# A change to a kernel

A Trainium2 kernel in raw Bass. Each change is traced through the code before it is run; then its result is given, and at the end why.

## The inputs

From the reference program:

~~~python
D_MODEL = 1024
BATCH = 1
SEQ = 256
DEPTH = 2
HEAD_DIM = 64
ATTN_WIDTH = D_MODEL
N_Q_HEADS = ATTN_WIDTH // HEAD_DIM
N_KV_HEADS = N_Q_HEADS // 4
Q_PER_KV = N_Q_HEADS // N_KV_HEADS
KV_WIDTH = N_KV_HEADS * HEAD_DIM
WINDOW = 128
ATTN_BLOCK = 128
D_INNER = D_MODEL
SSM_HEAD_DIM = 64
N_SSM_HEADS = D_INNER // SSM_HEAD_DIM
N_SSM_GROUPS = 2
SSM_HEADS_PER_GROUP = N_SSM_HEADS // N_SSM_GROUPS
D_STATE = 128
CONV_WIDTH = 4
CHUNK = 128
CONV_CH = D_INNER + 2 * N_SSM_GROUPS * D_STATE
MIX_WIDTH = ATTN_WIDTH + D_INNER
IN_SPLITS = tuple(int(s) for s in np.cumsum([ATTN_WIDTH, KV_WIDTH, KV_WIDTH, ATTN_WIDTH, D_INNER, CONV_CH]))
IN_WIDTH = IN_SPLITS[-1] + N_SSM_HEADS
DEEPNORM_ALPHA = (2.0 * DEPTH) ** 0.25
DEEPNORM_BETA = (8.0 * DEPTH) ** -0.25
LN_EPS = 1e-5
RMS_EPS = 1e-5
DEPTH_2 = 1
GRID_W = 64
EPS = 1e-6
D_CONV = 1024
CONV_WIDTH_2 = 3
N_HEADS = 8
N_KV_HEADS_2 = 2
HEAD_DIM_2 = 128
AXIS_DIM = HEAD_DIM_2 // 2
ROPE_THETA = 10000.0
Q_BLOCK = 128
def setup_inputs(seed=0):
    out = dict(first_inputs(seed))
    for name, value in second_inputs(seed + 1).items():
        if name != "x":
            out[name + "_2"] = value
    for name, value in third_inputs(seed + 2).items():
        if name != "x":
            out[name + "_3"] = value
    return out
def setup_inputs(seed=0):
    import zlib
    import numpy as np
    out = dict(_drawn_inputs(seed))
    spreads = {}
    factors = {'conv_b': 3.544,
     'ssm_norm_w': 3.882,
     'sinks': 4.005,
     'q_norm_g_2': 8.0,
     'k_norm_g_2': 8.0,
     'b_ada_3': 7.264,
     'norm_w_3': 7.271,
     'q_lora_norm_w_3': 8.0,
     'kv_lora_norm_w_3': 8.0,
     'w_uq_3': 3.139,
     'qn_nope_a_3': 8.0,
     'qn_rope_a_3': 8.0,
     'kn_nope_a_3': 8.0,
     'kn_rope_a_3': 8.0,
     'qn_b_3': 8.0,
     'kn_b_3': 8.0}
    for name, (base, spread) in spreads.items():
        noise = np.random.default_rng([zlib.crc32(name.encode()), seed]).standard_normal(out[name].shape)
        drawn = base * np.exp(spread * noise) if base else spread * noise
        out[name] = __import__('jax').numpy.asarray(drawn.astype(out[name].dtype))
    for name, factor in factors.items():
        out[name] = (out[name] * factor).astype(out[name].dtype)
    return out
~~~

## The kernel

This version passes the check below. Parts that the changes do not touch are left out, as marked.

~~~python
import concourse.bass as bass
from concourse import mybir
from contextlib import ExitStack
F32 = mybir.dt.float32
I32 = mybir.dt.int32
ALU = mybir.AluOpType
ACT = mybir.ActivationFunctionType
AX = mybir.AxisListType
NEG = -1.0e30
BLOCKS = (1, 2, 3)
class Queue:
    def __init__(self, name, sem):
        self.name, self.sem, self.n, self.items, self.seen = name, sem, 0, [], {}
# ... lines 14 to 22 left out
    def __call__(self, f, *a, after=(), inc=True, **k):
        self.items.append((self._waits(after), f, a, k, [(self.sem, 1)] if inc else []))
# ... lines 25 to 27 left out
    def seq(self, f, *a, after=(), **k):
        return self(f, *a, after=[self.last(), after], **k)
    def dma(self, f, *a, sem, after=(), **k):
        sem[1] += 16
        self.items.append((self._waits(after), f, a, k, [(sem[0], 16)]))
        return (sem[0], sem[1])
    def raw(self, f, after=()):
        self.items.append((self._waits(after), f, None, None, []))
    def branch(self, flag, limit, sub, after=()):
        self.items.append((self._waits(after), None, (flag, limit, sub), None, None))
    def last(self):
        return (self.sem, self.n)
# ... lines 40 to 63 left out
def program(nc, x, w_in, conv_w, conv_b, dt_bias, a_log, d_skip, ssm_norm_w, sinks, w_out, ln_g, ln_b,
# ... lines 65 to 71 left out
    with ctx:
        def sb(name, shape, dt=F32):
            return ctx.enter_context(nc.sbuf_tensor(name, shape, dt))
        def sem(name):
            return ctx.enter_context(nc.semaphore(name))
        def bank(i):
            return ctx.enter_context(nc.psum_tensor(f"bank{i}", [128, 512], F32))
        P = [bank(i) for i in range(8)]
        pfree = [[] for _ in range(8)]
        T = Queue("T", sem("s_t"))
        V = Queue("V", sem("s_v"))
        S = Queue("S", sem("s_s"))
        G = Queue("G", sem("s_g"))
        L = Queue("L", sem("s_l"))
        ve, se, ge, te, le = nc.vector, nc.scalar, nc.gpsimd, nc.tensor, nc.sync
        NR = 6
        ring = sb("ring", [128, NR, 4096])
        rsem = [[sem(f"s_r{i}"), 0] for i in range(NR)]
        rfree = [[] for _ in range(NR)]
        rat = [0]
        AR = 22848
        arena = sb("arena", [128, AR])
        def ar(off, *dims):
            n = 1
            for d in dims:
                n *= d
            assert off + n <= AR, (off, n)
            v = arena[:, off:off + n]
            if len(dims) == 2:
                v = v.rearrange("p (a b) -> p a b", b=dims[1])
            if len(dims) == 3:
                v = v.rearrange("p (a b c) -> p a b c", b=dims[1], c=dims[2])
            return v
        def now():
            return [q.last() for q in (T, V, S, G)]
        def load(srcs, width=512, kc=8):
            i = rat[0] % NR
            rat[0] += 1
            v = ring[:, i, 0:kc * width].rearrange("p (c n) -> p c n", n=width)
            tok = None
            for mk, src in srcs:
                tok = L.dma(le.dma_start, mk(v), src, sem=rsem[i], after=rfree[i])
            return i, v, tok
        def whole(v):
            return v
        h = sb("h", [128, 2, 1024])
        ident = sb("ident", [128, 128])
        tri = sb("tri", [128, 128])
        tris = sb("tris", [128, 128])
        ntri = sb("ntri", [128, 128])
        ones = sb("ones", [128, 128])
# ... lines 123 to 128 stand in the diff
        lsem = [sem("s_ln"), 0]
        gsem = [sem("s_gd"), 0]
        G(ge.memset, ident[:, :], 0.0)
        G(ge.memset, ones[:, :], 1.0)
        t_ones = G.last()
        G.seq(ge.affine_select, out=ident[:, :], in_=ident[:, :], compare_op=ALU.not_equal, fill=1.0,
              base=0, pattern=[[-1, 128]], channel_multiplier=1)
        G(ge.affine_select, out=tri[:, :], in_=ones[:, :], compare_op=ALU.is_ge, fill=0.0,
          base=0, pattern=[[1, 128]], channel_multiplier=-1)
        G(ge.affine_select, out=tris[:, :], in_=ones[:, :], compare_op=ALU.is_gt, fill=0.0,
          base=0, pattern=[[1, 128]], channel_multiplier=-1)
        t_const = G.seq(ge.tensor_scalar, ntri[:, :], tri[:, :], -1.0, 0.0, ALU.mult, ALU.add)
        t_h = L.dma(le.dma_start, h[:, :, :], x[0].rearrange("(t p) d -> p t d", p=128), sem=csem)
        t_h = [t_h]
        PK1, PK2, PK3 = (0, 132), 264, 560
        for ly in range(2):
            L.dma(le.dma_start, prm[:, PK1[ly]:PK1[ly] + 132], pk1[ly], sem=psem)
        L.dma(le.dma_start, prm[:, PK2:PK2 + 296], pk2, sem=psem)
        L.dma(le.dma_start, prm[:, PK3:PK3 + 381], pk3, sem=psem)
        t_prm = L.dma(le.dma_start, posi[:, :], pos3, sem=psem)
        def bcast(src, n):
            return bass.AP(tensor=src.tensor, offset=src.offset, ap=[[0, 128], [1, n]])
        def transpose_group(pairs, b, after):
            tok = None
            for n, (o, src) in enumerate(pairs):
                k, m = src.shape[0], src.shape[-1]
                tok = T(te.transpose, P[b][0:m, o:o + k], src, ident[0:k, 0:k],
                        after=[after, pfree[b], t_const] if n == 0 else (), inc=n == len(pairs) - 1)
            return tok
        def mm(out_, lhsT, rhs, k, nk, after=(), inc=None):
            return T(te.matmul, out_, lhsT, rhs, start=k == 0, stop=k == nk - 1, after=after,
                     inc=(k == nk - 1) if inc is None else inc)
        def to_T(src, dst, after, scale=None, bias=None, strided=False, banks=(0, 1, 2, 3), ts=(0, 1)):
            toks = []
            for t in ts:
                for j in range(2):
                    b = banks[(2 * t + j) % len(banks)]
                    prs = []
                    for i in range(4):
                        c = 4 * j + i
                        prs.append((128 * i, src[:, t, c:1024:8] if strided else src[:, t, c * 128:(c + 1) * 128]))
                    tk = transpose_group(prs, b, after[t])
                    dv, cols = dst[:, 4 * j:4 * j + 4, 128 * t:128 * t + 128], slice(128 * t, 128 * t + 128)
                    if scale is None:
                        pv = P[b][:, :].rearrange("p (a n) -> p a n", a=4)
                        tk = [S(se.copy, dv, pv, after=tk) if j else V(ve.tensor_copy, dv, pv, after=tk)]
                    else:
                        for i in range(4):
                            c = 4 * j + i
                            sc_, pi = scale[:, c:c + 1], P[b][:, 128 * i:128 * i + 128]
                            if j:
                                kw = {} if bias is None else {"bias": bias[:, c:c + 1]}
                                t2 = S(se.activation, dst[:, c, cols], pi, ACT.Identity, scale=sc_, after=tk, **kw)
                            elif bias is None:
                                t2 = V(ve.tensor_scalar, dst[:, c, cols], pi, sc_, None, ALU.mult, after=tk)
                            else:
                                t2 = V(ve.tensor_scalar, dst[:, c, cols], pi, sc_, bias[:, c:c + 1], ALU.mult, ALU.add,
                                       after=tk)
                        tk = [t2]
                    pfree[b] = tk
                    toks += tk
            return toks
        nb = [0, 8]
        def next_bank(lo=0, n=8):
            b = lo + nb[0] % min(n, nb[1])
            nb[0] += 1
            return b
        def g_feat(srcT, wtile, cols, evac, after, kc=8, lo=0, n=8):
# ... lines 197 to 211 left out
        def g_tok(srcT, wtile, n_cols, evac, after, kc=8, lo=0, n=8, off=0, free=True, ts=(0, 1)):
# ... lines 213 to 224 left out
        def run(gen):
            for _ in gen:
                pass
# ... lines 228 to 245 left out
        def copy_out(dst, src, after, scale=None):
            ebal[0] += 1
            if ebal[0] % 2:
                if scale is None:
                    return S(se.copy, dst, src, after=after)
                return S(se.mul, dst, src, scale, after=after)
            if scale is None:
                return V(ve.tensor_copy, dst, src, after=after)
            return V(ve.tensor_scalar, dst, src, scale, None, ALU.mult, after=after)
        tfree = [[], []]
        tat = [0]
        def silu_out(dst, src, after):
# ... lines 258 to 261 left out
            b = S(se.activation, tmp[:, i, 0:n], src, ACT.Tanh, scale=0.5, after=[after, tfree[i]])
# ... lines 263 to 269 left out
        def log1p_exp_neg_abs(dst, xin, w1, w2, after):
# ... lines 271 to 278 left out
            for k in (13, 11, 9, 7, 5, 3, 1):
                V.seq(ve.tensor_tensor, dst, dst, w2, ALU.mult)
                V.seq(ve.tensor_scalar, dst, dst, 2.0 / k, None, ALU.add)
# ... lines 282 to 287 stand in the diff
            hT = ar(0, 8, 256)
            qT = ar(2048, 8, 256)
            ssmT = qT
# ... lines 291 to 301 left out
            pT = ar(19520, 2, 512)
# ... lines 303 to 306 left out
            distm = sb("distm", [128, 256])
            G(ge.iota, distm[:, 0:256], pattern=[[-1, 256]], base=128, channel_multiplier=1,
              allow_small_or_imprecise_dtypes=True)
            G.seq(ge.affine_select, out=distm[:, 0:256], in_=distm[:, 0:256], compare_op=ALU.is_ge,
                  fill=1.0e30, base=128, pattern=[[-1, 256]], channel_multiplier=1)
            t_dist = G.seq(ge.affine_select, out=distm[:, 0:256], in_=distm[:, 0:256], compare_op=ALU.is_gt,
                           fill=1.0e30, base=0, pattern=[[1, 256]], channel_multiplier=-1)
            for ly in range(2):
                start = now()
                C_W, C_B, C_DT, C_A, C_D, C_N, C_S = (PK1[ly] + o for o in (0, 48, 60, 76, 92, 108, 116))
                wv = w_in[ly].rearrange("(c p) n -> p c n", p=128)
                def wt(o, n=512):
                    return load([(whole, wv[:, :, o:o + n])], n)
                t_hT = to_T(h, hT, [[t_h[0], start, t_prm], ()], ts=(0,))
                zpad = V(ve.memset, xb[:, :, 0:3], 0.0, after=start)
                V(ve.tensor_scalar, prm[:, C_B:C_B + 12], prm[:, C_B:C_B + 12], 0.5, None, ALU.mult, after=t_prm)
                t_cb = V.last()
                t_ea = S(se.activation, prm[:, C_A:C_A + 16], prm[:, C_A:C_A + 16], ACT.Exp, after=t_prm)
# ... lines 325 to 341 left out
                def ev_dt(ps, t, tk):
                    return V(ve.tensor_tensor, dtr[:, t, :], ps, prm[:, C_DT:C_DT + 16], ALU.add, after=[tk, t_prm])
# ... lines 344 to 348 left out
                def projections(sides):
                    w_dt, w_kv = wt(5120, 16), wt(1024)
                    for t in range(2):
                        if t:
                            t_hT.extend(to_T(h, hT, [(), t_h[-1]], ts=(1,)))
                        yield from g_tok(hT, w_dt, 16, ev_dt, t_hT, ts=(t,), free=t == 1)
                        yield from g_tok(hT, w_kv, 256,
                                         lambda ps, t, tk: keep(t_v, copy_out(vt[:, t, :], ps, tk)), t_hT,
                                         off=256, free=False, ts=(t,))
                    yield from g_feat(hT, w_kv, [sl(0), sl(1)],
                                      lambda ps, i, tk: keep(t_q, copy_out(kT[:, i, :], ps, tk)), t_hT)
                    for kp in range(2):
                        yield from g_feat(hT, wt(512 * kp), pairs,
                                          lambda ps, i, tk: keep(t_q, copy_out(qT[:, 4 * kp + i, :], ps, tk, 0.125)),
                                          t_hT)
                    def gate(g):
                        yield from g_feat(hT, wt(1536 + 512 * g), pairs,
                                          lambda ps, i, tk: keep(t_za, silu_out(zaT[:, 4 * g + i, :], ps, tk)), t_hT)
                    att = [attention(), 2]
                    sides.append(att)
                    yield from gate(0)
                    yield from gate(1)
                    for g in (2, 0, 1):
                        yield from g_feat(hT, wt(3584 + 512 * g), [sl(f) for f in range(4)],
                                          lambda ps, i, tk: conv(4 * g + i, (ps, tk)), t_hT)
                    sides.append([ssm(), 1])
                    for g in range(2):
                        yield from g_tok(hT, wt(2560 + 512 * g), 512,
                                         lambda ps, t, tk: keep(t_zs, silu_out(zs[:, t, 512 * g:512 * g + 512], ps, tk)),
                                         t_hT)
                    while att in sides:
                        yield
                    yield from out_attn()
                wo = w_out[ly]
                wo_a, wo_s = [], []
                ob = {(t, n): 4 + 2 * t + n for t in range(2) for n in range(2)}
                def out_attn():
                    nb[1] = 4
                    tl["sc"] = T.last()
                    G.dma(ge.dma_start, lng, bcast(ln_g[ly], 1024), sem=lsem, after=[tl["sc"], tl["att"]])
                    tl["ln"] = G.dma(ge.dma_start, lnb, bcast(ln_b[ly], 1024), sem=lsem)
                    for n in range(2):
                        ns = slice(512 * n, 512 * n + 512)
                        wo_a.append(load([(lambda v, a=a, kp=kp: v[64 * a:64 * a + 64, 4 * kp:4 * kp + 4, :],
                                           wo[0:1024, ns].rearrange("(k a g d) n -> k a d g n", k=2, a=2, g=4)[kp, a])
                                          for a in range(2) for kp in range(2)]))
                    for n in range(2):
                        ns = slice(512 * n, 512 * n + 512)
                        wo_s.append(load([(whole, wo[1024:2048, ns].rearrange("(c p) n -> p c n", p=128))]))
                    for n in range(2):
                        for t in range(2):
                            b = ob[t, n]
                            for c in range(8):
                                m = mm(P[b][:, :], zaT[:, c, 128 * t:128 * t + 128], wo_a[n][1][:, c, :], c, 16,
                                       after=[wo_a[n][2], tl["att"], pfree[b]] if c == 0 else (), inc=c == 7)
                                if c == 3:
# ... lines 405 to 410 stand in the diff
                    batches = [(qb, kp) for qb in range(2) for kp in range(2)]
                    yield from scores(0, batches[0], [], probs)
                    yield from scores(1, batches[1], [], probs)
                    while len(t_za) < 4:
                        yield
                    for i, bt in enumerate(batches):
                        m = yield from values(i, bt, probs, pT_free)
                        if i + 2 < 4:
                            yield from scores(i + 2, batches[i + 2], m, probs)
                        elif i == 2:
                            tl["sc2"] = m
                    tl["att"] = V.last()
                def scores(n, bt, sc_free, probs):
# ... lines 424 to 428 left out
                    for g2 in range(2):
                        bs = (next_bank(), next_bank())
                        for gi in range(2):
                            for a in range(2):
                                g = 2 * g2 + gi
                                m = mm(P[bs[a]][:, 256 * gi:256 * gi + nk],
                                       qT[64 * a:64 * a + 64, 4 * kp + g, qb * 128:qb * 128 + 128],
                                       kT[64 * a:64 * a + 64, kp, 0:nk], 0, 1, after=[t_q, pfree[bs[a]]])
                        for gi in range(2):
                            for a in range(2):
                                g = 2 * g2 + gi
                                slope = 2.0 ** (-8.0 * (8 * kp + 4 * a + g + 1) / 16)
                                v = V(ve.scalar_tensor_tensor, sc[:, 2 * g + a, 0:nk], distm[:, k0:256], -slope,
                                      P[bs[a]][:, 256 * gi:256 * gi + nk], ALU.mult, ALU.add,
                                      after=[m, t_dist, sc_free])
                        pfree[bs[0]] = pfree[bs[1]] = [v]
                        yield
                    V(ve.tensor_copy, sc[:, :, nk:nk + 1].rearrange("p (g a) b -> p g (a b)", a=2),
                      prm[:, C_S + 8 * kp:C_S + 8 * kp + 8].rearrange("p (a g) -> p g a", a=2), after=t_prm)
                    V.seq(ve.tensor_reduce, mx, sc[:, :, 0:nk + 1], AX.X, ALU.max)
                    v = V.seq(ve.tensor_scalar, mx, mx, -1.0, None, ALU.mult)
                    for i in range(8):
                        s = S(se.activation, sc[:, i, 0:nk + 1], sc[:, i, 0:nk + 1], ACT.Exp,
                              bias=mx[:, i:i + 1], accum_out=sume[:, i:i + 1], after=v)
# ... lines 453 to 640 left out
                def layer_norm(t, toks):
# ... lines 642 to 649 left out
                    rsqrt(rs[:, t:t + 1], rs[:, t:t + 1], 1.0, 1e-5, V.last())
                    V.seq(ve.tensor_scalar, h[:, t, :], h[:, t, :], mv[:, t, 0:1], rs[:, t:t + 1],
                          ALU.subtract, ALU.mult)
                    V.seq(ve.tensor_tensor, h[:, t, :], h[:, t, :], lng, ALU.mult, after=tl["ln"])
                    t_h.append(V.seq(ve.tensor_tensor, h[:, t, :], h[:, t, :], lnb, ALU.add))
                done = out_ssm(0)
                tl["sT", 1] = to_T(y, ssmT, [(), tl[1]], scale=prm[:, C_N:C_N + 8], ts=(1,))
# ... lines 657 to 659 left out
        if 1 in BLOCKS:
# ... lines 661 to 675 left out
        def norm_scale(src, dst, mul, eps, after, junk):
            ss = sm[:, 0:2]
            for t in range(2):
                s = S(se.activation, junk[:, t, :], src[:, t, :], ACT.Square, accum_out=ss[:, t:t + 1], after=after)
            v = rsqrt(ss, ss, mul, eps, [s, V.last()])
            return [V(ve.tensor_scalar, dst[:, t, :], src[:, t, :], ss[:, t:t + 1], None, ALU.mult, after=[v, s])
                    for t in range(2)]
# ... lines 683 to 688 stand in the diff
            ccp = ar(2048, 8, 258)
            zT = ar(4112, 8, 256)
            qk = ar(6160, 2, 1280)
# ... lines 692 to 695 left out
            pT = ar(17936, 2, 512)
            sc = ar(15888, 8, 256)
            qr = ar(15888, 2, 1280)
            oT = ar(6160, 8, 256)
            mg = ar(18960, 8, 256)
            sq = ar(18960, 10, 128)
# ... lines 702 to 709 stand in the diff
                return load([(whole, (wv if w is None else w)[:, :, o:o + n])], n)
            v = norm_scale(h, un, 1.0 / 1024, 1e-6, [t_h, start], zT.rearrange("p a b -> p (a b)").rearrange("p (t n) -> p t n", t=2))
            t_u = to_T(un, uT, v, scale=prm[:, C_1:C_1 + 8])
# ... lines 713 to 721 left out
            for g in range(2):
                proj_tok(uT, wt(3072 + 512 * g), 512, ev_qk(512 * g, 512), t_u)
            w_kv = wt(4096)
            proj_tok(uT, w_kv, 256, ev_qk(1024, 256), t_u, free=False)
            t_v = []
            proj_tok(uT, w_kv, 256, lambda ps, t, tk: t_v.append(copy_out(vt[:, t, :], ps, tk)) or t_v[-1], t_u, off=256)
            t_cc, t_z, t_g, t_mg, t_qr, t_o = {}, [], [], [], [], []
            wc = w_conv_out_2[0].rearrange("(c p) n -> p c n", p=128)
            def conv_branch():
                def cols():
                    return [sl(f) for f in range(4)]
                for g in range(2):
# ... lines 734 to 736 left out
                    yield from g_feat(uT, wt(1024 + 512 * g), cols(), ev_cc, t_u)
                for o, dst in ((4608, gcT), (5632, gaT)):
                    for g in range(2):
                        def ev_g(ps, i, tk):
                            t_g.append(S(se.activation, dst[:, 4 * g + i, :], ps, ACT.Tanh, scale=0.5, after=tk))
                            return t_g[-1]
                        yield from g_feat(uT, wt(o + 512 * g), cols(), ev_g, t_u)
                for g in range(2):
                    def ev_cx(ps, i, tk):
# ... lines 746 to 748 left out
                        V.seq(ve.tensor_scalar, zT[:, ch, :], ccp[:, ch, 0:256], prm[:, C_C + ch:C_C + ch + 1], None,
# ... lines 750 to 769 left out
            def attention():
# ... lines 771 to 803 left out
                for qb in range(2):
                    for j in range(4):
# ... lines 806 to 814 left out
                        for i in range(2):
                            hd = 2 * j + i
                            s = S(se.activation, sc[:, hd, :], P[b][:, 256 * i:256 * i + 256], ACT.Exp, scale=SCL,
                                  bias=mx[:, hd:hd + 1], accum_out=sume[:, hd:hd + 1], after=[v, smr])
# ... lines 819 to 822 left out
                    for j in range(2):
                        v = V.seq(ve.tensor_tensor, sc[:, 4 * j:4 * j + 4, :], sc[:, 4 * j:4 * j + 4, :],
                                  bc(col1(sume[:, 4 * j:4 * j + 4]), 256), ALU.mult)
                    yield
                    yield
                    for j in range(2):
                        for ii in range(2):
                            b = next_bank()
                            m = transpose_group([(256 * i + 128 * k, sc[:, 4 * j + 2 * ii + i, 128 * k:128 * k + 128])
                                                 for i in range(2) for k in range(2)], b, v)
                            c = copy_out(pT[:, ii, :], P[b][:, :], [m, pfr[ii]])
                            pfree[b] = [c]
                            yield
                            b = next_bank()
                            for i in range(2):
                                for k in range(2):
                                    m = mm(P[b][:, 128 * i:128 * i + 128], vt[:, k, 128 * j:128 * j + 128],
                                           pT[:, ii, 256 * i + 128 * k:256 * i + 128 * k + 128], k, 2,
# ... lines 841 to 847 left out
                    smr = T.last()
            weave(conv_branch(), [[attention(), 1]])
            wa = w_attn_out_2[0].rearrange("(c p) n -> p c n", p=128)
            for g in range(2):
                def ev_ya(ps, i, tk, g=g):
# ... lines 853 to 855 left out
                          ALU.add, ALU.mult, after=[tk, tfree[f]])
                    tfree[f] = [V.seq(ve.tensor_tensor, mg[:, 4 * g + i, :], mg[:, 4 * g + i, :], tmp[:, f, 0:256],
                                      ALU.add)]
# ... lines 859 to 864 stand in the diff
                    hv = h[:, t, 512 * g:512 * g + 512]
                    return V(ve.scalar_tensor_tensor, hv, ps, 0.5, hv, ALU.mult, ALU.add, after=tk)
                proj_tok(mg, wt(512 * g, w=wo), 512, ev_h, t_mg)
            t_h = [V.last()]
# ... lines 869 to 874 left out
            hT = ar(7168, 2, 512)
# ... lines 876 to 892 left out
            ebi = sb("ebi", [1, 128], I32)
# ... lines 894 to 899 left out
            G(ge.iota, io, pattern=[[1, 128]], base=0, channel_multiplier=0, allow_small_or_imprecise_dtypes=True,
              after=start)
            G(ge.iota, g128, pattern=[[128, NG], [0, 4]], base=0, channel_multiplier=0,
# ... lines 903 to 911 left out
            t_u = [to_T(u, u2, v, scale=g2, strided=True, ts=(t,), banks=(0, 1) if t == 0 else (2, 3)) for t in range(2)]
# ... lines 913 to 948 left out
            b = next_bank()
            mm(P[b][:, 0:64], tris[:, :], mk[:, 0, :], 0, 1, after=[v, pfree[b]])
            mm(P[b][:, 64:128], tris[:, :], mk[:, 1, :], 0, 2)
            mm(P[b][:, 64:128], ones[:, :], mk[:, 0, :], 1, 2)
            mm(P[b][:, 128:192], ones[:, :], mk[:, 0, :], 0, 2)
            m = mm(P[b][:, 128:192], ones[:, :], mk[:, 1, :], 1, 2)
# ... lines 955 to 964 left out
            V.seq(ve.tensor_tensor, nb8, bc(col1(cnt), 8),
                  io32.rearrange("p (a b) -> p a b", a=1).broadcast_to([128, 64, 8]), ALU.is_gt, after=t_io)
            V.seq(ve.tensor_reduce, cnt, nb8[:, :, 1:8], AX.X, ALU.add)
            V.seq(ve.tensor_tensor_scan, pend, ones[:, 0:64], cnt, 0.0, ALU.mult, ALU.add)
# ... lines 969 to 974 left out
            for k, E in enumerate((E1, E2)):
# ... lines 976 to 979 left out
            def overflow_experts():
                V.seq(ve.tensor_scalar, jk[:, 0, :], pend, iov, 0.0, ALU.is_le, ALU.add, accum_out=rw[:, 8:9])
                v = V.seq(ve.tensor_scalar, rw[:, 8:9], rw[:, 8:9], 63.0, None, ALU.min)
                m = mm(P[7][0:1, 0:128], rw[:, 8:9], ident[:, :], 0, 1, after=[v, pfree[7], t_const])
                V.seq(ve.tensor_copy, ebi[0:1, 0:127], P[7][0:1, 0:127], after=m)
# ... lines 985 to 997 stand in the diff
                                       after=ufree[i])
                for j in range(4):
                    def f(j=j):
                        src = w[0, bass.ds(ids[j], 1)].rearrange("o (p c) n -> p (o c n)", p=128)
                        return le.dma_start(v[:, j, :], src[:, 2048 * half:2048 * half + 2048])
                    tok = L.dma(f, sem=usem[i], after=ufree[i])
# ... lines 1004 to 1025 left out
            def gather(g):
# ... lines 1027 to 1029 left out
                for j in range(2):
                    b = 4 + j
                    for i in range(4):
                        c = 4 * j + i
                        for t in range(2):
                            m = mm(P[b][:, 128 * i:128 * i + 128], u[:, t, c:1024:8],
# ... lines 1036 to 1044 left out
            def experts(g, tx, tw, more, ids=None):
# ... lines 1046 to 1074 left out
                for half in range(2):
                    i, v, tok = load_unit(w2_2, half, g, ids)
                    w4 = v.rearrange("p j (c n) -> p j c n", c=2)
                    for c in range(2):
                        for n in range(2):
                            for j in range(4):
                                k = 2 * half + c
                                m = mm(P[2 + n][32 * j:32 * j + 32, :], hT[:, f, 128 * k + 32 * j:128 * k + 32 * j + 32],
                                       w4[:, j, c, 512 * n:512 * n + 512], k, 4,
                                       after=[tok, th, pfree[2 + n]] if j == 0 and c == 0 else (),
                                       inc=c == 1 and j == 3 and n == 1)
# ... lines 1086 to 1095 left out
                for t in range(2):
                    for n in range(2):
                        b = 6 + n
                        m = mm(P[b][:, :], SwT[:, f, 128 * t:128 * t + 128], yy[:, f, 512 * n:512 * n + 512], 0, 1,
# ... lines 1100 to 1109 left out
            def branch(name, first, limit, build):
                nonlocal T, V, S, L
                keep_q = T, V, S, L
                subs = [Queue(q.name, sem(f"{name}_{q.name}")) for q in keep_q]
                for sq_, q in zip(subs, keep_q):
                    sq_.seen = dict(q.seen)
                T, V, S, L = subs
                ids = {}
                def read_ids(eng):
                    for j in range(4):
                        ids[j] = eng.value_load(ebi[0:1, first + j:first + j + 1], min_val=0, max_val=63)
                L.raw(read_ids)
                build(ids)
                ends = [q.last() for q in subs]
                for q in subs:
                    q.raw(lambda eng: None, after=ends)
                T, V, S, L = keep_q
                for q, sq_ in zip(keep_q, subs):
                    q.branch(ebi[0:1, 127:128], limit, sq_, after=t_eb)
# ... lines 1129 to 1143 stand in the diff
            nonlocal t_h
            import math
            start = now()
            for q_ in (T, V, S):
                q_.raw(lambda eng: None, after=t_prm)
            hT = ar(0, 8, 256)
            un = ar(2048, 2, 1024)
            qa = ar(2048, 2, 768)
            gbc = ar(4096, 1024)
# ... lines 1153 to 1163 left out
            ka = ar(19008, 2, 768)
            qaT = ar(0, 8, 256)
            kaT = ar(2048, 8, 256)
            qbT = ar(20544, 4, 256)
# ... lines 1168 to 1217 stand in the diff
            for t in range(2):
                V.seq(ve.tensor_scalar, ang[:, 16 * t:16 * t + 16], prm[:, C_INV:C_INV + 16], posf[:, t:t + 1], None,
                      ALU.mult)
# ... lines 1221 to 1228 left out
            S(se.activation, sn, ang, ACT.Sin, after=V.last())
            s = S(se.activation, co, ang, ACT.Sin, scale=0.5)
# ... lines 1231 to 1234 left out
            ss = sm[:, 164:166]
            for t in range(2):
                s = S(se.activation, junk[:, t, :], h[:, t, :], ACT.Square, accum_out=ss[:, t:t + 1],
# ... lines 1238 to 1244 stand in the diff
            tp = {}
            def ev_tok(key, dst, off):
                tp[key] = []
# ... lines 1248 to 1264 left out
            proj_tok(hT, wt(1184), 512, ev_tok("qb", qkb, 0), t_u)
            proj_tok(hT, wt(1696), 512, ev_tok("kb", qkb, 512), t_u)
            fx = sm[:, 168:184]
            def ev_f(ps, t, tk):
                return V(ve.tensor_tensor, fx[:, 8 * t:8 * t + 8], ps, prm[:, C_F:C_F + 8], ALU.add, after=tk)
            proj_tok(hT, wt(2720, 8), 8, ev_f, t_u)
            t_f = V.last()
# ... lines 1272 to 1274 left out
            def filler(sides):
                yield from g_tok(hT, wt(0, 384), 384, ev_tok("cq", cq, 0), t_u)
                yield from g_tok(hT, wt(384, 288), 288, ev_tok("ckv", ckv, 0), t_u)
                prep = [prepare(sides), 1]
                sides.append(prep)
                yield from g_tok(hT, wt(2208), 512, ev_tok("vb", vb, 0), t_u)
                yield from g_feat(hT, wt(672), [sl(f) for f in range(4)],
                                  lambda ps, i, tk: t_ga.append(silu_out(gaT[:, i, :], ps, tk)) or t_ga[-1], t_u)
                yield from g_feat(hT, wt(2728), [sl(f) for f in range(4)],
# ... lines 1284 to 1423 left out
            def attend(sc, pT, scores, scl, vview, gT, t_gate_, t_out, mx, sume, t_in, free):
# ... lines 1425 to 1438 left out
                for qb in range(2):
                    nk = 256 if qb else 128
                    nj = nk // 128
                    for hb in range(2):
# ... lines 1443 to 1448 left out
                        for i in range(4):
                            s = S(se.activation, sc[:, i, 0:nk], sc[:, i, 0:nk], ACT.Exp, scale=scl,
                                  bias=mx[:, i:i + 1], accum_out=sume[:, i:i + 1], after=v)
# ... lines 1452 to 1457 left out
                        for c2 in range(2):
# ... lines 1459 to 1463 left out
                            free = m
# ... lines 1465 to 1470 left out
            def mla_scores(qb, hd, nk, dst, after):
                b = next_bank()
                m = mm(P[b][:, 0:nk], qaT[0:96, hd, qb * 128:qb * 128 + 128], kaT[0:96, hd, 0:nk], 0, 1,
# ... lines 1474 to 1480 left out
            def fox_scores(qb, hd, nk, dst, after):
                b = next_bank()
                half = hd % 2
                mm(P[b][:, 0:nk], qbT[64 * half:64 * half + 64, hd // 2, qb * 128:qb * 128 + 128],
                   kbT[64 * half:64 * half + 64, hd // 2, 0:nk], 0, 1, after=[after, pfree[b]])
                m = mm(P[b][:, 256:384], bc(nlf[:, hd:hd + 1], 128), tri[:, :], 0, 1)
                if qb:
                    mm(P[b][:, 384:512], bc(nlf[:, 8 + hd:9 + hd], 128), tri[:, :], 0, 2)
                    m = mm(P[b][:, 384:512], bc(nlf[:, hd:hd + 1], 128), ones[:, :], 1, 2)
# ... lines 1490 to 1501 left out
                         after=[tk, t_mg])
            def ev_a(ps, i, tk):
                v = V(ve.scalar_tensor_tensor, mga[:, i, :], mga[:, i, :], 1.0, ps, ALU.add, ALU.mult,
# ... lines 1505 to 1510 stand in the diff
            t_m = V.last()
            wo = w_out_3[0].rearrange("(c p) n -> p c n", p=128)
            for g in range(2):
                def ev_h(ps, t, tk, g=g):
# ... lines 1515 to 1517 left out
                    v = V(ve.scalar_tensor_tensor, tmp[:, f, :], ps, 0.5, gbc[:, 512 * g:512 * g + 512],
                          ALU.mult, ALU.mult, after=[tk, t_gate, tfree[f]])
                    tfree[f] = [V.seq(ve.tensor_tensor, hv, hv, tmp[:, f, :], ALU.add)]
                    return v
                proj_tok(mga, load([(whole, wo[:, :, 512 * g:512 * g + 512])]), 512, ev_h, t_m)
            t_h = [V.last()]
        if 3 in BLOCKS:
            block3()
        osem = [sem("s_o"), 0]
        t_o = L.dma(le.dma_start, out[0].rearrange("(t p) d -> p t d", p=128), h[:, :, :], sem=osem, after=t_h)
# ... lines 1528 to 1530 left out
        def _(eng):
            L.play(eng)
        @block.gpsimd
        def _(eng):
            G.play(eng)
        @block.scalar
        def _(eng):
            S.play(eng)
        @block.vector
        def _(eng):
            V.play(eng)
        @block.tensor
        def _(eng):
            T.play(eng)
_INS = ["x", "w_in", "conv_w", "conv_b", "dt_bias", "a_log", "d_skip", "ssm_norm_w", "sinks", "w_out", "ln_g", "ln_b",
        "norm1_g_2", "w_in_2", "conv_w_2", "q_norm_g_2", "k_norm_g_2", "w_conv_out_2", "w_attn_out_2", "w_o_2",
        "norm2_g_2", "w_group_2", "w_router_2", "w1_2", "w3_2", "w2_2", "c_3", "positions_3", "w_ada_3", "b_ada_3",
# ... lines 1548 to 1568 left out
def _pack2(i):
# ... lines 1570 to 1573 left out
    wr = np.concatenate([i["w_group_2"][0], i["w_router_2"][0]], axis=1)
# ... lines 1575 to 1604 left out
~~~

## The check

Each version is built for the chip and then run in the instruction-level simulator with its race detector on. The run must end, and the outputs must be finite and agree with the reference within bounds. A version can fail by a data race, a semaphore race, a deadlock, NaN or inf, wrong values, a read of memory that it has not written, or a refusal by the build. The simulator fills memory that was never written with NaN and refuses most reads of bytes that still belong to an earlier tile. The race detector takes semaphore waits and drains, with what follows from them, as order. Queue order serves between TensorE's matmuls and transposes, except in the row-tile case below; on another engine it does not order a compute instruction's write after an earlier compute instruction's read, whatever the distance. It also counts as data races, when nothing orders them, two engines on one PSUM bank and 32-partition quadrant, reads included; two matmuls from different row tiles of one tiling mode into one bank and quadrant; and two Pool instructions in which different Q7 cores both read or both write the same 16 partitions, the cores being counted from each operand's start partition. A wait on an engine's compute instruction covers its earlier compute instructions. Most reads of SBUF or PSUM bytes last written under another tensor's name are refused, padding included.

## Change 1, to the kernel above

~~~diff
--- before.py
+++ after.py
@@ -123,6 +123,7 @@
         tmp = sb("tmp", [128, 2, 512])
         sm = sb("sm", [128, 640])
         prm = sb("prm", [128, 942])
+        mod = sb("mod", [128, 32])
         posi = sb("posi", [128, 2], I32)
         csem = [sem("s_c"), 0]
         psem = [sem("s_p"), 0]
@@ -282,6 +283,41 @@
             return V.seq(ve.tensor_tensor, dst, dst, w1, ALU.mult)
         def bc(ap, n):
             return ap.broadcast_to([*ap.shape[:-1], n])
+        t_mod = []
+        def modulation(adr, free):
+            c_n, c_c, c_b = (PK3 + o for o in (0, 8, 16))
+            wad = w_ada_3[0].rearrange("(c p) n -> p c n", p=128)
+            t_ad = []
+            for r in range(2):
+                tiles = [load([(whole, wad[:, :, 512 * (3 * r + n):512 * (3 * r + n) + 512])]) for n in range(3)]
+                bs = [next_bank() for n in range(3)]
+                for c in range(8):
+                    for n, b in enumerate(bs):
+                        m = mm(P[b][32 * n:32 * n + 1, :], prm[:, c_c + c:c_c + c + 1], tiles[n][1][:, c, :], c, 8,
+                               after=[tiles[n][2], t_prm, pfree[b]] if c == 0 else ())
+                for n, b in enumerate(bs):
+                    rfree[tiles[n][0]] = [m]
+                    tk = V(ve.tensor_copy, adr[32 * n:32 * n + 1, r, :], P[b][32 * n:32 * n + 1, :], after=[m, free])
+                    pfree[b] = [tk]
+                    t_ad.append(tk)
+                yield
+            for n, ks in enumerate(((0, 1, 2, 3, 12, 13, 14, 15), (4, 5, 6, 7, 16, 17, 18, 19),
+                                    (8, 9, 10, 11, 20, 21, 22, 23))):
+                b = next_bank()
+                for i, k in enumerate(ks):
+                    r, o = (k // 4) // 3, 128 * (k % 4)
+                    m = mm(P[b][:, k:k + 1], adr[32 * n:32 * n + 1, r, o:o + 128], ones[32 * n:32 * n + 1, 0:1], 0, 1,
+                           after=[t_ad, pfree[b]] if i == 0 else ())
+                for k in (ks[0], ks[4]):
+                    if k < 16:
+                        V(ve.tensor_tensor, mod[:, k:k + 4], P[b][:, k:k + 4], prm[:, c_b + k:c_b + k + 4], ALU.add,
+                          after=m)
+                    else:
+                        V(ve.tensor_copy, mod[:, k + 8:k + 12], P[b][:, k:k + 4], after=m)
+                pfree[b] = [V.last()]
+            t_mod.append(V.seq(ve.scalar_tensor_tensor, mod[:, 16:24], mod[:, 8:16], 1.0, prm[:, c_n:c_n + 8],
+                               ALU.add, ALU.mult))
+            yield
         def block1():
             nonlocal t_h
             ALPHA = (2.0 * 2) ** 0.25
@@ -405,6 +441,8 @@
                                     yield
                             yield
                         rfree[wo_a[n][0]] = [m]
+                    if ly:
+                        yield from modulation(pT, tl["att"])
                 tl = {}
                 def attention():
                     pT_free, probs = [[], []], {}
@@ -683,6 +721,7 @@
         def block2():
             nonlocal t_h
             start = now()
+            rat[0] += 1
             for q_ in (T, V, S):
                 q_.raw(lambda eng: None, after=t_prm)
             uT = ar(0, 8, 256)
@@ -702,8 +741,6 @@
             cs = ar(21008, 4, 64)
             un = ar(15888, 2, 1024)
             C_1, C_C, C_Q, C_2 = (PK2 + o for o in (0, 8, 32, 288))
-            wr = ar(21264, 576).rearrange("p (c n) -> p c n", n=72)
-            t_wr = G.dma(ge.dma_start, wr, pk_router, sem=gsem, after=start)
             t_cs = G.dma(ge.dma_start, cs, rope_cs, sem=gsem, after=start)
             wv = w_in_2[0].rearrange("(c p) n -> p c n", p=128)
             def wt(o, n=512, w=None):
@@ -859,6 +896,8 @@
                     t_mg.append(V.last())
                     return v
                 proj_feat(oT, wt(512 * g, w=wa), [sl(f) for f in range(4)], ev_ya, t_o)
+            wr = ar(11904, 576).rearrange("p (c n) -> p c n", n=72)
+            t_wr = G.dma(ge.dma_start, wr, pk_router, sem=gsem, after=V.last())
             wo = w_o_2[0].rearrange("(c p) n -> p c n", p=128)
             for g in range(2):
                 def ev_h(ps, t, tk, g=g):
@@ -985,13 +1024,17 @@
                 v = V.seq(ve.tensor_copy, ebi[0:1, 127:128], pend[0:1, 63:64])
                 pfree[7] = [v]
                 return v
-            ufree = [[rfree[2 * i], rfree[2 * i + 1]] for i in range(3)]
-            usem = [[sem(f"s_u{i}"), 0] for i in range(3)]
+            first = (rat[0] % NR) // 2
+            assert rat[0] % 2 == 0
+            order = [(first + i) % 3 for i in range(3)]
+            ubuf = [ring[:, 2 * p:2 * p + 2, :].rearrange("p a n -> p (a n)") for p in order] + [ar(14440, 8192)]
+            ufree = [[rfree[2 * p], rfree[2 * p + 1]] for p in order] + [start]
+            usem = [[sem(f"s_u{i}"), 0] for i in range(4)]
             uat = [0]
             def load_unit(w, half, g, ids):
-                i = uat[0] % 3
+                i = uat[0] % 4
                 uat[0] += 1
-                v = ring[:, 2 * i:2 * i + 2, :].rearrange("p a n -> p (a n)").rearrange("p (j n) -> p j n", j=4)
+                v = ubuf[i].rearrange("p (j n) -> p j n", j=4)
                 if ids is None:
                     src = w[0, 4 * g:4 * g + 4].rearrange("j (p c) n -> p j (c n)", p=128)
                     return i, v, L.dma(le.dma_start, v, src[:, :, 2048 * half:2048 * half + 2048], sem=usem[i],
@@ -1129,15 +1172,15 @@
             for g in range(16, NG):
                 saved = [list(x) for x in pfree], list(tfree), list(ufree), list(gfree), list(wfree), list(xfree), \
                     t_h, usem
-                usem = [[sem(f"s_v{g}_{i}"), 0] for i in range(3)]
+                usem = [[sem(f"s_v{g}_{i}"), 0] for i in range(4)]
                 def build(ids, g=g):
                     tx, tw = gather(g)
                     experts(g, tx, tw, False, ids)
                 branch(f"b{g}", 4 * (g - 16), 4 * (g - 16), build)
                 pfree[:], tfree[:], ufree[:], gfree[:], wfree[:], xfree[:] = saved[:6]
                 t_h, usem = saved[6:]
-            for i in range(NR):
-                rfree[i] = [ufree[i // 2]]
+            for i, p in enumerate(order):
+                rfree[2 * p] = rfree[2 * p + 1] = [ufree[i]]
         if 2 in BLOCKS:
             block2()
         def block3():
@@ -1168,50 +1211,19 @@
             kbT = ar(21568, 4, 256)
             sc = ar(8512, 8, 256)
             pT = ar(15680, 2, 256)
-            adr = ar(16960, 2, 512)
             msk = ar(22592, 2, 128)
             junk = ar(18048, 2, 1024)
-            C_N, C_CC, C_B, C_QL, C_KL, C_F, C_QN, C_KN, C_QB, C_KB, C_INV = (
-                PK3 + o for o in (0, 8, 16, 32, 35, 37, 45, 141, 237, 301, 365))
+            C_QL, C_KL, C_F, C_QN, C_KN, C_QB, C_KB, C_INV = (
+                PK3 + o for o in (32, 35, 37, 45, 141, 237, 301, 365))
             t_gbc = G.dma(ge.dma_start, gbc, bgate3, sem=gsem, after=start)
             G(ge.memset, msk[:, :, :], 0.0, after=start)
             G.seq(ge.affine_select, out=msk[:, 0, 64:128], in_=msk[:, 0, 64:128], compare_op=ALU.is_ge, fill=NEG,
                   base=-64, pattern=[[0, 64]], channel_multiplier=1)
             t_msk = G.seq(ge.affine_select, out=msk[:, 1, :], in_=msk[:, 1, :], compare_op=ALU.is_ge, fill=NEG,
                           base=0, pattern=[[-1, 128]], channel_multiplier=1)
-            wad = w_ada_3[0].rearrange("(c p) n -> p c n", p=128)
-            t_ad = []
-            for r in range(2):
-                tiles = [load([(whole, wad[:, :, 512 * (3 * r + n):512 * (3 * r + n) + 512])]) for n in range(3)]
-                for c in range(8):
-                    for n in range(3):
-                        m = mm(P[n][32 * n:32 * n + 1, :], prm[:, C_CC + c:C_CC + c + 1], tiles[n][1][:, c, :], c, 8,
-                               after=[tiles[n][2], t_prm, pfree[n], start] if c == 0 else ())
-                for n in range(3):
-                    rfree[tiles[n][0]] = [m]
-                    tk = V(ve.tensor_copy, adr[32 * n:32 * n + 1, r, :], P[n][32 * n:32 * n + 1, :], after=m)
-                    pfree[n] = [tk]
-                    t_ad.append(tk)
-            shs = sm[:, 0:16]
-            for n, b, ks in ((0, 3, (0, 1, 2, 3, 12, 13, 14, 15)), (1, 6, (4, 5, 6, 7)), (2, 7, (8, 9, 10, 11))):
-                for k in ks:
-                    r, o = (k // 4) // 3, 128 * (k % 4)
-                    m = mm(P[b][:, k:k + 1], adr[32 * n:32 * n + 1, r, o:o + 128], ones[32 * n:32 * n + 1, 0:1], 0, 1,
-                           after=[t_ad, pfree[b]])
-                for k in (ks[0], ks[4]) if n == 0 else (ks[0],):
-                    V(ve.tensor_tensor, shs[:, k:k + 4], P[b][:, k:k + 4], prm[:, C_B + k:C_B + k + 4], ALU.add,
-                      after=m)
-                pfree[b] = [V.last()]
-            t_a1 = V.seq(ve.scalar_tensor_tensor, sm[:, 16:24], shs[:, 8:16], 1.0, prm[:, C_N:C_N + 8],
-                         ALU.add, ALU.mult)
-            for i in range(2):
-                n = 1 + i
-                b = 4 + i
-                m = mm(P[b][:, :], ones[32 * n:32 * n + 1, 0:128], adr[32 * n:32 * n + 1, 1, :], 0, 1,
-                       after=[t_ad, pfree[b]])
-                gv = gbc[:, 512 * i:512 * i + 512]
-                t_gate = V(ve.tensor_tensor, gv, gv, P[b][:, :], ALU.add, after=[m, t_gbc])
-                pfree[b] = [t_gate]
+            if 1 not in BLOCKS:
+                run(modulation(ar(16960, 2, 512), start))
+            shs = mod[:, 0:16]
             ang, nn, sn, co = (sm[:, o:o + 32] for o in (32, 64, 96, 128))
             posf = sm[:, 160:162]
             V.seq(ve.tensor_copy, posf, posi[:, :], after=t_prm)
@@ -1238,7 +1250,7 @@
                       after=[t_h, start])
             v = rsqrt(ss, ss, 1.0 / 1024, 1e-6, [s, V.last()])
             v = [V(ve.tensor_scalar, un[:, t, :], h[:, t, :], ss[:, t:t + 1], None, ALU.mult, after=v) for t in range(2)]
-            t_u = to_T(un, hT, [[v[0], t_a1], v[1]], scale=sm[:, 16:24], bias=shs[:, 0:8])
+            t_u = to_T(un, hT, [v[0], v[1]], scale=mod[:, 16:24], bias=shs[:, 0:8])
             wv = w_in_3[0].rearrange("(c p) n -> p c n", p=128)
             def wt(o, n=512):
                 return load([(whole, wv[:, :, o:o + n])], n)
@@ -1505,6 +1517,14 @@
                       after=[tk, t_mg])
                 V.seq(ve.tensor_tensor, mga[:, i, :], mga[:, i, :], mgb[:, i, :], ALU.add)
                 return v
+            for i in range(2):
+                b = next_bank()
+                for c in range(4):
+                    m = mm(P[b][:, 128 * c:128 * c + 128], bc(mod[:, 24 + 4 * i + c:25 + 4 * i + c], 128), ident[:, :],
+                           0, 1, after=[t_mod, pfree[b]] if c == 0 else (), inc=c == 3)
+                gv = gbc[:, 512 * i:512 * i + 512]
+                t_gate = V(ve.tensor_tensor, gv, gv, P[b][:, :], ALU.add, after=[m, t_gbc])
+                pfree[b] = [t_gate]
             sides = []
             weave(filler(sides), sides)
             proj_feat(gaT, wa[0], [sl(f) for f in range(8)], ev_a, t_oa, kc=4)
~~~

### Trace

1. The diff, in order.
 - A new SBUF tensor `mod` [128, 32].
 - A new generator `modulation(adr, free)`: six `load` slots, banks from `next_bank()`, scratch `adr`, result `mod`, token `t_mod`.
 - `out_attn` ends with `yield from modulation(pT, tl["att"])` when `ly` is 1.
 - Block 2: `rat[0] += 1`; `wr` moves to `ar(11904, 576)` and is loaded later.
 - `load_unit` gets four buffers (three ring pairs in rotated order plus `ar(14440, 8192)`) and four semaphores; the closing `rfree` assignment follows `order`.
 - Block 3 loses its own modulation. `shs` and the scale come from `mod`, and the gate is broadcast through `ident` just before `filler`.

2. Does `mod` hold the right columns? For n=0, k=0..3 gives r=0 and k=12..15 gives r=1, that is column blocks 0 and 3. For n=1 the blocks are 1 and 4; for n=2, 2 and 5. V adds biases into `mod[:, 0:4]`, `12:16`, `4:8` and `8:12`. The copies for k=16 and k=20 land in `mod[:, 24:28]` and `28:32`. The last `V.seq` waits for the earlier V writes and fills `16:24`. All 32 columns are written under that name before block 3, so the mapping holds.

3. Are the PSUM banks of `modulation` safe? `nb[1] = 4` confines `next_bank()` to banks 0..3, while `ob` holds 4..7. Three consecutive picks are distinct, and each first matmul waits on `pfree[b]`. First-phase outputs sit at partitions 0, 32 and 64 with K=128. In the second phase each n has one row position and its own bank. Repeated `start` on single columns clears bits and not data, as the Trainium skill's PSUM page states, so finished columns survive. All 24 first-phase matmuls are built without a yield between them. No bank fault is visible here.

4. Is `adr` = `pT` free? The V copies wait on `tl["att"]`, set after the last attention batch, whose V evacuation is expected to follow the reads of `pT`. The decisive lines of `values` are left out. The readers of `adr` wait on all of `t_ad`. Nothing printed contradicts it.

5. Are the ring slots that `modulation` takes free? `load` does `i = rat[0] % NR`, with NR = 6, and guards with `after=rfree[i]` as it stands at build time. Per-layer loads in `projections`: w_dt and w_kv 2, queries 2, gates 2, conv 3, zs 2, giving 11. `out_attn` adds `wo_a` 2 and `wo_s` 2, giving 15. Layer 1 starts at count 15 if the left-out lines load nothing; the relative distance below does not depend on that.
 - `wo_a`: counts 26, 27, slots 2, 3.
 - `wo_s`: counts 28, 29, slots 4, 5.
 - `modulation`, r=0: counts 30, 31, 32, slots 0, 1, 2.
 - `modulation`, r=1: counts 33, 34, 35, slots 3, 4, 5.

6. Slots 2 and 3 close: `rfree[wo_a[n][0]] = [m]` runs in the `out_attn` loop before `modulation` is entered. Slots 4 and 5 hold `wo_s`. Has anything consumed `wo_s` by then? The printed `out_attn` matmuls read only `wo_a`, chunks c = 0..7 of 16. The second half comes with `done = out_ssm(0)`, at the layer's top level beside `to_T(y, ssmT, [(), tl[1]], ...)`. That line needs the SSM side's token, so it is built after the weave in which `projections` ran `out_attn` to its end. The body of `out_ssm` is left out, but no earlier printed line reads `wo_s`.

7. Could `rfree[4]` still hold the DMA back? At count 34 it is the token of the tile that preceded `wo_s` in that slot, the same list that guarded the `wo_s` load itself. It names no reader of `wo_s`. L has also waited, for slot 3, on the last `out_attn` matmul; that matmul waited on `wo_a` and banks, not on `wo_s` arrival.

8. So two DMAs write the same full slot (8 × 512 = 4096 words per partition), `wo[1024:2048, ns]` and then `wad[...]`, both from the sync queue, and no wait on the first completion lies between them. Does the queue order them? The Trainium skill's DMA page says that two DMAs through the same engine are not ordered and that only the completion semaphore orders them. The write-write pair is therefore unordered on slot 4, and likewise on slot 5.

9. What follows in values? T is in program order: the r=1 matmuls wait for the adaLN tiles, and `out_ssm` then reads slots 4 and 5 through `wo_s[n][1]`, finding w_ada columns. Layer 1's SSM projection would be wrong as well. On the semaphore, T's wait for the adaLN tile needs the slot's full total, so no separate fault arises there.

10. Remaining places. `ubuf[3]` spans 14440..22632, under 22848. Its `start` guard and the live arena tensors depend on left-out lines. The `order` rotation maps slot pairs consistently in both directions. The move of `wr` to 11904 follows `V.last()`; its new neighbours are in left-out lines.

11. Block 3: `to_T` drops `t_a1`, but T waits on `v[0]`, a later V token that covers the write of `mod`, and S and V read after T. The gate: `bc(mod column, 128)` against `ident` gives mod[n] in every row, four disjoint 128-column pieces in one bank, with `t_mod` and `t_gbc` waited. This closes.

12. Weighing: the reuse of slots 4 and 5 lies on every schedule. The unordered pair of DMA writes is met while layer 1 runs, before any output is compared; the wrong projection would be the next symptom. The forecast is a data race on the ring, with wrong values as the alternative.

Verdict before the run: it fails with a data race (chance of passing: 6 in 100).

### Result

The version failed with a data race.

~~~text
RaceCondition: Single-core race (core 0)
WRITE(ring) without proper synchronization with prior op WRITE(ring) that updates s_r4 to 80, but this WRITE only waited on s_r4 >= 64. Both are SDMA packets (numbered per (queue, engine) ring, over the whole run, in the order their producers registered them): prior is packets on HWDGE queue of SP (qSPDynamicHW) engines 0,1,2,3,4,5,6,7,8,9,10,11,12,13,14,15 (#46 on engine 0); current is packets on HWDGE queue of SP (qSPDynamicHW) engines 0,1,2,3,4,5,6,7,8,9,10,11,12,13,14,15 (#52 on engine 0): same ring (engine 0), but no packet from #46 up to (not including) #52 carries DMB or WB, and a bit o [cut]
Prior Instruction I-121 :  SP DMACopy wait:S[s_t]>=252 out=[dt.float32@ring_set+16384:[[24576, 128], [512, 8], [1, 512]]] in=[dt.float32@in_w_out_set+3145728:[[1024, 128], [131072, 8], [1, 512]]] queue=qSPDynamicHW mode=Copy oob_is_err=True cce_op=AluOpType.bypass single_packet=False ant_dge_precooked=True  update:S[s_r4]+=16
Current Instruction I-132 :  SP DMACopy out=[dt.float32@ring_set+16384:[[24576, 128], [512, 8], [1, 512]]] in=[dt.float32@in_w_ada_3_set+2048:[[3072, 128], [393216, 8], [1, 512]]] queue=qSPDynamicHW mode=Copy oob_is_err=True cce_op=AluOpType.bypass single_packet=False ant_dge_precooked=True  update:S[s_r4]+=16
~~~

## Trying a fix

Steps 5 to 8 found this fault. I-121 is `wo_s` for n=0, count 28 on slot 4, which brings `s_r4` to 80. I-132 is `w_ada_3` at offset 2048, r=1 and n=1, count 34. `rfree[4]` covers only 64. The repair has to put `wo_s` behind the modulation.

~~~diff
--- before.py
+++ after.py
@@ -430,7 +430,4 @@
                                           for a in range(2) for kp in range(2)]))
                     for n in range(2):
-                        ns = slice(512 * n, 512 * n + 512)
-                        wo_s.append(load([(whole, wo[1024:2048, ns].rearrange("(c p) n -> p c n", p=128))]))
-                    for n in range(2):
                         for t in range(2):
                             b = ob[t, n]
@@ -444,4 +441,7 @@
                     if ly:
                         yield from modulation(pT, tl["att"])
+                    for n in range(2):
+                        ns = slice(512 * n, 512 * n + 512)
+                        wo_s.append(load([(whole, wo[1024:2048, ns].rearrange("(c p) n -> p c n", p=128))]))
                 tl = {}
                 def attention():
~~~

In layer 1 the modulation takes counts 28 to 33, slots 4, 5, 0, 1, 2, 3. The readers of `wo_a` in slots 2 and 3 are already in `rfree`. `wo_s` takes 34 and 35, again slots 4 and 5, behind the r=0 matmuls. The total of loads and its parity stay. What remains is risk from left-out lines: banks shared with `ssm`, the arena ranges of `pT`, `wr` and the fourth buffer. Chance of passing: 77 in 100.

The patched version passed the check.

The pass confirms that the slots close with `wo_s` built last in `out_attn`. It was not run on a chip. The patch cures the fault: the r=0 matmuls now guard slots 4 and 5. It gives up layer 1's loading of `wo_s` ahead of the modulation. "The repair has to put `wo_s` behind the modulation" is too strong: building the modulation after the matmuls that read `wo_s` would also serve. The forecast's remaining risks rested on left-out lines.

## Why change 1 failed

The rule is that of the Trainium skill's DMA page: one queue does not order the writes of two DMAs, and only the completion semaphore does. Before the change `wo_s` was the last load of its layer, so its slots were taken again only by loads built after `out_ssm`. A chip is harmed too: once both DMAs have landed, the slot cannot hold both tiles intact, so at least one of the two readers takes wrong weights (not run).

The trace in hindsight. Steps 5 to 8 decided it, and they hold. One slip, in step 3: "All 24 first-phase matmuls are built without a yield between them". There are 24 per round and 48 in all, with a yield between the rounds; no conclusion depends on it. Step 6 inferred the place of `out_ssm`, whose body is left out; the message's wait on only 64 agrees. Step 4 (`pT`) and step 10 (`ubuf[3]`, `wr`) rested on left-out lines; the patched version keeps those choices, so the check accepts them there. Step 9 is too certain in saying that `out_ssm` finds w_ada columns: by step 8 the two writes are unordered, so the slot may instead hold some or all of `wo_s`, and then the r=1 modulation is wrong. The SSM error was not seen in a run, and the patch removes its cause.

To carry over. When loads are added to a ring whose guard is read at build time, count the slots and check that every tile still unread in a reused slot has had its reader recorded before the new load is built. The queue does not order a DMA's write after an earlier DMA's write.
